# A change to a kernel

A Trainium2 kernel in Tile for eight cores. Each change is traced through the code before it is run; then its result is given, and at the end why.

## The inputs

From the reference program:

~~~python
D_MODEL = 1024
BATCH = 1
SEQ = 1024
DEPTH = 1
CHUNK = 64
RET_HEADS = 4
RET_QK_DIM = 256
RET_V_DIM = 256
RET_QK = RET_HEADS * RET_QK_DIM
RET_V = RET_HEADS * RET_V_DIM
POOL_WINDOWS = (2, 4, 8, 16)
POOL_GROUPS = 4
POOL_GROUP_DIM = 256
POOL_WIDTH = POOL_GROUPS * POOL_GROUP_DIM
N_BRANCH = 2
IN_WIDTH = 2 * RET_QK + 2 * RET_V + POOL_WIDTH + N_BRANCH * D_MODEL
D_FF = 2816
ROPE_BASE = 10000.0
NORM_EPS = 1e-6
FFN_RES_WEIGHT = 0.5
kernel_name = "hybrid_retention_pool_macaron"
_drawn_inputs = setup_float32
def setup_float32(seed: int = 0) -> dict:
    key = jax.random.key(0)
    ks = jax.random.split(key, 20)
    f32 = jnp.float32
    def nrm(k, shape, fan_in):
        return jax.random.normal(k, shape, f32) * (fan_in ** -0.5)
    def gain(k, shape):
        return 1.0 + 0.02 * jax.random.normal(k, shape, f32)
    return {
        "x": jax.random.normal(ks[0], (BATCH, SEQ, D_MODEL), f32),
        "norm_ffn1": gain(ks[1], (DEPTH, D_MODEL)),
        "ffn1_w_in": nrm(ks[2], (DEPTH, D_MODEL, 2 * D_FF), D_MODEL),
        "ffn1_w_out": nrm(ks[3], (DEPTH, D_FF, D_MODEL), D_FF),
        "norm_mix": gain(ks[4], (DEPTH, D_MODEL)),
        "w_in": nrm(ks[5], (DEPTH, D_MODEL, IN_WIDTH), D_MODEL),
        "gate_bias": 0.02 * jax.random.normal(ks[6], (DEPTH, N_BRANCH, D_MODEL), f32),
        "pool_w": nrm(ks[7], (DEPTH, POOL_GROUPS, POOL_GROUP_DIM, POOL_GROUP_DIM), POOL_GROUP_DIM),
        "pool_scale": gain(ks[8], (DEPTH, POOL_WIDTH)),
        "w_ret_up": nrm(ks[9], (DEPTH, RET_V, D_MODEL), RET_V),
        "w_pool_up": nrm(ks[10], (DEPTH, POOL_WIDTH, D_MODEL), POOL_WIDTH),
        "w_out": nrm(ks[11], (DEPTH, D_MODEL, D_MODEL), D_MODEL),
        "norm_ffn2": gain(ks[12], (DEPTH, D_MODEL)),
        "ffn2_w_in": nrm(ks[13], (DEPTH, D_MODEL, 2 * D_FF), D_MODEL),
        "ffn2_w_out": nrm(ks[14], (DEPTH, D_FF, D_MODEL), D_FF),
        "norm_final": gain(ks[15], (D_MODEL,)),
    }
def setup_float32(seed=0):
    import zlib
    import numpy as np
    out = dict(_drawn_inputs(seed))
    spreads = {}
    factors = {'norm_ffn1': 5.562,
     'norm_mix': 3.919,
     'gate_bias': 8.0,
     'pool_scale': 20.9,
     'norm_ffn2': 21.38,
     'norm_final': 8.187}
    for name, (base, spread) in spreads.items():
        noise = np.random.default_rng([zlib.crc32(name.encode()), seed]).standard_normal(out[name].shape)
        drawn = base * np.exp(spread * noise) if base else spread * noise
        out[name] = __import__('jax').numpy.asarray(drawn.astype(out[name].dtype))
    for name, factor in factors.items():
        out[name] = (out[name] * factor).astype(out[name].dtype)
    return out
def setup_inputs():
    return {k: jnp.asarray(v).astype(jnp.bfloat16) for k, v in setup_float32(0).items()}
~~~

## The kernel

This version passes the check below. Parts that the changes do not touch are left out, as marked.

~~~python
import math
import ml_dtypes
import numpy as np
from concourse import bass, mybir
from concourse.libnrt import PhysicalAddress, logical_to_physical_core_id
from concourse.replica_groups import get_dma_mask_from_physical
BF = mybir.dt.bfloat16
F32 = mybir.dt.float32
ACT = mybir.ActivationFunctionType
ALU = mybir.AluOpType
ENG = mybir.EngineType
D = 1024
T = 256
P = 128
FF = 2816
FH = FF // 2
NJ = FH // P
KD = D // P
EPS = 1e-6
GROUPS = [list(range(8))]
W1_GROUPS = ((0, 1), (2, 3), (4, 5), (6, 7), (8, 9, 10))
def input_shard_spec():
    return {
        "x": (None, ("core_a", "core_b"), None),
        "ffn1_w_out": (None, "hbm", None),
        "ffn2_w_out": (None, "hbm", None),
        "gate_bias": (None, None, "hbm"),
        "pool_w": (None, "hbm", None, None),
        "pool_scale": (None, "hbm"),
        "w_ret_up": (None, None, "hbm"),
        "w_pool_up": (None, None, "hbm"),
        "w_out": (None, "hbm", None),
    }
# ... lines 34 to 67 left out
            def band(j_pos, i_pos):
                ig = 256 * t + i_pos
                cnt = np.minimum(ig + 1.0, float(win))
                v = np.where((j_pos <= i_pos) & (j_pos > i_pos - win), 1.0 / cnt, 0.0)
                return v - (j_pos == i_pos)
            jl = np.arange(P)[:, None].astype(np.float64)
            pb[r, :, g, 0:256] = band(jl, il[None, :])
            pb[r, :, g, 256:384] = band(jl + 128, il[None, 128:])
            if t > 0:
                pb[r, :, g, 384:400] = band(jl - 128, il[None, :16])
    return tabs.astype(bf), masks.astype(bf), pb.astype(bf), coef.astype(np.float32)
def kernel(tc, ins, outs):
    nc = tc.nc
    out = outs[0]
    tabs_np, masks_np, pb_np, coef_np = _tables()
    tabs_d = nc.inline_tensor(tabs_np, name="c_tabs")
    masks_d = nc.inline_tensor(masks_np, name="c_masks")
    pb_d = nc.inline_tensor(pb_np, name="c_pb")
    coef_d = nc.inline_tensor(coef_np, name="c_coef")
    V, S, PE, G = nc.vector, nc.scalar, nc.tensor, nc.gpsimd
    with (
        tc.tile_pool(name="wts", bufs=1) as wp,
        tc.tile_pool(name="cst", bufs=1) as cp,
        tc.tile_pool(name="per", bufs=1) as pp,
        tc.tile_pool(name="wrk", bufs=2) as kp,
        tc.tile_pool(name="ps", bufs=1, space=bass.MemoryType.PSUM) as psp,
        tc.tile_pool(name="dr", bufs=1, space=bass.MemoryType.DRAM) as dp,
        tc.manual_schedule(engines={ENG.PE, ENG.SP, ENG.Activation, ENG.DVE, ENG.Pool}),
    ):
        def acc():
            return psp.tile([P, 512], F32, name="acc", tag="acc", bufs=6)
        def trp():
            return psp.tile([P, 8, P], BF, name="trp", tag="trp", bufs=2)
        rx = {}
        for nm, shape in (
            ("f1_0", [P, D]), ("f1_1", [P, D]),
            ("st0", [P, D]), ("st1", [P, D]), ("st2", [P, D]),
            ("ph", [P, 512]),
            ("pl", [P, 4, T]), ("rt", [P, 4, T]),
        ):
            rx[nm] = pp.tile(shape, BF, name="rx_" + nm)
        rx["fin0"] = dp.tile([3, P, 2, 512], BF, name="rx_fin0")
        rx["near"] = pp.tile([P, 3, 258], F32, name="rx_near")
        rx["far"] = pp.tile([P, 4, 258], F32, name="rx_far")
        xin = pp.tile([P, 2, D], BF, name="xin", tag="xth")
        xsrc = ins["x"][0].rearrange("(b p) d -> p b d", p=P)
        nc.sync.dma_start(out=xin[:, 0], in_=xsrc[:, 0])
        pid_sp = nc.sync.partition_id()
        wsp = nc.sync.snap(pid_sp % 2)
        ident = cp.tile([P, P], BF, name="ident")
        vec0 = cp.tile([8, P], BF, name="vec0")
        vec = cp.tile([40, P], BF, name="vec")
        vrow = lambda nm, pat, **k: ins[nm][:].rearrange(pat, **k)
        S.dma_start(out=vec0[:], in_=vrow("norm_ffn1", "o (c p) -> (o c) p", p=P))
        S.dma_start(out=xin[:, 1], in_=xsrc[:, 1])
        ones = cp.tile([P, P], BF, name="ones")
        V.memset(ones[:], 1.0)
        G.affine_select(
            out=ident[:], in_=ones[:], pattern=[[-1, P]], compare_op=ALU.is_equal, fill=0.0,
            base=0, channel_multiplier=1,
        )
        V.memset(vec[0:8], 0.0)
        marker = cp.tile([1, 2], F32, name="marker")
        def mark():
            return G.memset(marker[:], 0.0)
        def after(load, trigger):
            tc.add_manual_dep(
                load.ins, trigger.ins.name,
                mybir.DependencyInfo(mybir.DependencyClass.Sync, mybir.DependencyReason.DATA),
                reason="the exchange goes first",
            )
        w1g = {}
        w2t = []
        def load_w1(name, gi, tag, halves=(0, 1), split=(1, 1)):
            src = ins[name][0].rearrange("(c p) f -> p c f", p=P)
            js = W1_GROUPS[gi]
            n = len(js) * P
            if halves[0] == 0:
                w1g[gi] = wp.tile([P, 2, KD, n], BF, name=f"w1_{gi}", tag=tag)
            t = w1g[gi]
# ... lines 148 to 156 left out
        def load_ffn_out(name, parts=((0, 0, 6), (1, 0, 5))):
            src = ins[name][0].rearrange("(c p) d -> p c d", p=P)
            dmas = []
            for gi, a, b in parts:
                if a == 0:
                    w2t[gi:gi + 1] = [wp.tile([P, (6, 5)[gi], D], BF, name=f"w2_{gi}", tag=f"w2_{gi}")]
                for n, off in enumerate((wsp * (-512) + 512, wsp * 512)):
                    dmas.append(nc.sync.dma_start(
                        out=w2t[gi][:, a:b, n * 512:(n + 1) * 512],
                        in_=src[:, gi * 6 + a:gi * 6 + b, bass.ds(off, 512)],
                    ))
            return dmas[0]
        wsec = {}
        wis = ins["w_in"][0].rearrange("(c p) (s e) -> p c s e", p=P, e=512)
        def load_sec(nm, sec, tag, split=1):
            wsec[nm] = wp.tile([P, KD, 512], BF, name="ws_" + nm, tag=tag)
            step = KD // split
            return [nc.sync.dma_start(
                out=wsec[nm][:, k:k + step].unsqueeze(2), in_=wis[:, k:k + step, bass.ds(wsp + sec, 1), :]
            ) for k in range(0, KD, step)][0]
        wup = {}
        def load_up(nm, key, tag):
            t = wp.tile([P, 2, 4, 512], BF, name="wu_" + nm, tag=tag)
            src = ins[key][0].rearrange("(h c p) e -> p h c e", h=2, p=P)
            dma = nc.sync.dma_start(out=t[:, 0:1], in_=src[:, bass.ds(wsp, 1)])
            nc.sync.dma_start(out=t[:, 1:2], in_=src[:, bass.ds(wsp * (-1) + 1, 1)])
            wup[nm] = t
            return dma
        for gi in range(5):
            load_w1("ffn1_w_in", gi, f"A{gi}", split=((2, 2), (2, 1))[gi] if gi < 2 else (1, 1))
        w2s = ins["ffn1_w_out"][0].rearrange("(c p) d -> p c d", p=P)
        for gi in range(2):
            w2t.append(wp.tile([P, (6, 5)[gi], D], BF, name=f"w2_{gi}", tag=f"w2_{gi}"))
        for n in range(2):
            cs = slice(n * 512, (n + 1) * 512)
            for a, b in ((0, 6), (6, 11)) if n == 0 else ((0, 6), (6, 9), (9, 11)):
                gi = a // 6
                nc.sync.dma_start(out=w2t[gi][:, a - gi * 6:b - gi * 6, cs], in_=w2s[:, a:b, cs])
        load_sec("v", 4, "Bv")
        nc.sync.dma_start(out=vec[8:16], in_=vrow("norm_mix", "o (c p) -> (o c) p", p=P))
        nc.sync.dma_start(out=vec[16:24], in_=vrow("norm_ffn2", "o (c p) -> (o c) p", p=P))
        nc.sync.dma_start(out=vec[24:32], in_=vrow("gate_bias", "o b (c p) -> (o b c) p", p=P))
        nc.sync.dma_start(out=vec[32:36], in_=vrow("pool_scale", "o (c p) -> (o c) p", p=P))
        tabs = cp.tile([P, 2, 2, 2, T], BF, name="tabs")
        masks = cp.tile([P, 2, 384], BF, name="masks")
        pb = cp.tile([P, 2, 400], BF, name="pb")
        coef = cp.tile([P, 8], F32, name="coef")
        def load_tables(pairs):
            dmas = []
            for dst, src in pairs:
                letters = " ".join("abcdefg"[: len(dst.shape)])
                dmas.append(nc.sync.dma_start(
                    out=dst,
                    in_=src[bass.ds(pid_sp, 1)].rearrange(f"o {letters} -> (o a) {letters[2:]}"),
                ))
            return dmas[0]
        gfin = cp.tile([P, D], BF, name="gfin")
        negh = cp.tile([P, 4], F32, name="negh")
        V.memset(negh[:], -0.5)
        inv256 = cp.tile([P, 1], BF, name="inv256")
        warm = cp.tile([P, 512], BF, name="warm")
        V.memset(warm[:], 0.0)
        V.memset(inv256[:], 1.0 / 256.0)
        V.memset(rx["near"][:], 0.0)
        V.memset(rx["far"][:], 0.0)
        S.activation(cp.tile([1, 1], BF, name="tabl")[:], warm[0:1, 0:1], ACT.Silu)
        NSEM = 12
        with tc.collective(
            replica_groups=GROUPS,
            shared_outs=[t[:] for t in rx.values()],
            sems=NSEM,
        ) as cc:
            sems = list(cc.sems)
            nxt = [0]
            def route(arm, dst_logical):
                ph = logical_to_physical_core_id(dst_logical, arm.node_id_4)
                pa = PhysicalAddress.from_phys(ph)
                return pa, get_dma_mask_from_physical(arm.pa.phys, ph)
            def take_sem():
                nxt[0] += 1
                return sems[nxt[0] - 1]
            ring = [take_sem() for _ in range(4)]
            turn = [0]
            def pair_send(dst, src):
                sem = ring[turn[0] % 4]
                turn[0] += 1
                for arm in tc.SwitchCoreId([ENG.Pool], n=128):
                    pa, mask = route(arm, arm.logical ^ 1)
                    cc.remote_dma(
                        dst, src, remote_sem=sem, pid=pa.pnc, routing_id=pa.rid,
                        dma_engine_mask=mask,
                    )
                return lambda: cc.wait_inc(sem, 16, acquire=[dst], expected_ns=0)
            gT = cp.tile([P, 40], F32, name="gT")
            hbias = cp.tile([P, 8], F32, name="hbias")
            def new_ss():
                return kp.tile([P, 4], F32, name="ss", tag="ss", bufs=4)
            def square(h, n, ss):
                junk = kp.tile([P, 512], BF, name="junk", tag="b16", bufs=4)
                S.activation(
                    junk[:], h[:, n * 512:(n + 1) * 512], ACT.Square,
                    scale=1.0 / 32.0, accum_out=ss[:, n:n + 1],
                )
            def square_v(src, init, dst):
                junk = kp.tile([P, 512], BF, name="junk", tag="b16", bufs=4)
                n = src.shape[1]
                V.tensor_tensor_reduce(
                    junk[:, 0:n], src, src, 1.0 / 1024.0, init, ALU.mult, ALU.add, dst
                )
            def inv_pow(ss):
                G.tensor_tensor(ss[:, 3:4], ss[:, 2:3], negh[:, 0:1], ALU.pow)
            def scale(h, ss, nv=640):
                un = kp.tile([P, D], BF, name="un", tag="un", bufs=1)
                V.tensor_scalar(un[:, 0:nv], h[:, 0:nv], ss[:, 3:4], None, ALU.mult)
                S.activation(un[:, nv:D], h[:, nv:D], ACT.Copy, scale=ss[:, 3:4])
                return un
            def norm_T(un, b, goff, uT, nact=3):
                bs = slice(b * P, (b + 1) * P)
                for q in range(2):
                    pt = trp()
                    for c in range(4):
                        PE.transpose(pt[:, c, :], un[:, (q * 4 + c) * P:(q * 4 + c + 1) * P], ident[:])
                    if q == 0:
# ... lines 280 to 282 left out
                        )
                    else:
                        for c in range(nact):
                            S.activation(uT[:, 4 + c, bs], pt[:, c, :], ACT.Copy,
                                         scale=gT[:, goff + 4 + c:goff + 5 + c])
                        for c in range(nact, 4):
                            V.tensor_scalar(uT[:, 4 + c, bs], pt[:, c, :], gT[:, goff + 4 + c:goff + 5 + c],
                                            None, ALU.mult)
            def ffn_half(ps, uT, j, half, t0, n, ks=range(KD), off=0, first=True):
                gi = next(i for i, g in enumerate(W1_GROUPS) if j in g)
                jo = (j - W1_GROUPS[gi][0]) * P
                for k in ks:
                    PE.matmul(
                        ps[:, half * 256 + off:half * 256 + off + n],
                        lhsT=w1g[gi][:, half, k, jo:jo + P],
                        rhs=uT[:, k, t0:t0 + n],
                        start=first and k == 0, stop=k == KD - 1,
                    )
            def ffn_gate(ps, t0, n, rb):
                sg = kp.tile([P, 256], BF, name="sg", tag="sg", bufs=2)
                if rb is None:
                    S.activation(sg[:, 0:n], ps[:, 0:n], ACT.Silu)
                else:
                    gs = kp.tile([P, 256], F32, name="gs", tag="f32t", bufs=3)
                    V.tensor_tensor(gs[:, 0:n], ps[:, 0:n], rb[:, t0:t0 + n], ALU.mult)
                    S.activation(sg[:, 0:n], gs[:, 0:n], ACT.Silu)
                return sg
            def ffn_act(ps, sg, actT, j, t0, n):
                V.tensor_tensor(actT[:, j, t0:t0 + n], sg[:, 0:n], ps[:, 256:256 + n], ALU.mult)
            def ffn_in(uT, actT, js, t0, n, rb=None):
                late = []
                for j in js:
                    ps = acc()
                    for half in range(2):
                        ffn_half(ps, uT, j, half, t0, n)
                    late.append((ps, ffn_gate(ps, t0, n, rb), actT, j, t0, n))
                    if rb is None or len(late) > 1:
                        ffn_act(*late.pop(0))
                for args in late:
                    ffn_act(*args)
            def out_mm(lhs, rhs, nk, b, n, ps=None, ks=None):
                bs = slice(b * P, (b + 1) * P)
                ns = slice(n * 512, (n + 1) * 512)
                ps = ps or acc()
                for k in ks or range(nk):
                    PE.matmul(ps[:], lhsT=lhs[:, k, bs], rhs=rhs(k, ns), start=k == 0, stop=k == nk - 1)
                return ps
            def out_evac(ps, n, b, res, hl, sb, whole=False, r=None, late=None):
                ns = slice(n * 512, (n + 1) * 512)
                if r is None:
                    S.copy(sb[:, ns], ps[:])
                else:
                    S.activation(sb[:, ns], ps[:], ACT.Copy, scale=r[:, 3:4])
                half = 0.5 if r is None else r[:, 0:1]
                def add():
                    V.scalar_tensor_tensor(hl[:, ns], ps[:], half, res[:, ns], ALU.mult, ALU.add)
                if late is None:
                    add()
                else:
                    late.append(add)
                if not whole:
# ... lines 344 to 346 left out
            def combine_a(hl, b, ss):
                for n in range(2):
                    ns = slice(n * 512, (n + 1) * 512)
                    V.scalar_tensor_tensor(hl[:, ns], rx[f"f1_{b}"][:, ns], 0.5, hl[:, ns], ALU.mult, ALU.add)
                    square(hl, n, ss)
            def combine(hl, b, n, ss):
                ns = slice(n * 512, (n + 1) * 512)
                V.scalar_tensor_tensor(hl[:, ns], rx[f"f1_{b}"][:, ns], 0.5, hl[:, ns], ALU.mult, ALU.add)
                if n == 0:
                    square(hl, 0, ss)
                else:
                    V.tensor_scalar(ss[:, 1:2], ss[:, 0:1], EPS, None, ALU.add)
                    square_v(hl[:, ns], ss[:, 1:2], ss[:, 2:3])
                    inv_pow(ss)
            def sendbuf():
                return kp.tile([P, D], BF, name="sb", tag="sb", bufs=2)
            w2k = lambda k, ns: w2t[0][:, k, ns] if k < 6 else w2t[1][:, k - 6, ns]
            wps = acc()
            def warm_up(n):
                for i in range(n):
                    PE.matmul(wps[:], lhsT=warm[:, 0:P], rhs=warm[:], start=True, stop=True)
            warm_up(4)
            xss = [cp.tile([P, 4], F32, name=f"xss{b}") for b in range(2)]
            uT1 = pp.tile([P, KD, T], BF, name="uT1", tag="uT", bufs=2)
            def x_T(b, mid=None):
                pts = []
                for cs in ((0, 1, 2), (3, 4, 5), (6, 7)):
                    pt = acc()[:].rearrange("p (a b) -> p a b", a=4)
                    for i, c in enumerate(cs):
                        PE.matmul(pt[:, i, :], lhsT=xin[:, b, c * P:(c + 1) * P], rhs=ident[:], start=True, stop=True)
                    pts.append(pt)
                    if mid:
                        mid()
                        mid = None
                return pts
            def x_evac(b, pts):
                bs = slice(b * P, (b + 1) * P)
                def evac(pt, i, c, n):
                    V.tensor_tensor(
                        uT1[:, c:c + n, bs], pt[:, i:i + n, :],
                        gT[:, c:c + n].unsqueeze(2).to_broadcast([P, n, P]), ALU.mult,
                    )
                evac(pts[0], 0, 0, 1)
                evac(pts[0], 1, 1, 2)
                for i in range(3):
                    S.activation(uT1[:, 3 + i, bs], pts[1][:, i, :], ACT.Copy, scale=gT[:, 3 + i:4 + i])
                evac(pts[2], 0, 6, 2)
            def gain_T():
                vt = trp()
                PE.transpose(vt[:, 0, 0:8], vec0[:], ident[0:8, 0:8])
                V.tensor_copy(gT[:, 0:8], vt[:, 0, 0:8])
# ... lines 398 to 406 left out
            for b in range(2):
                dg = kp.tile([P, 512], BF, name="dg", tag="b16", bufs=4)[:, 0:P]
                V.tensor_scalar(dg, ident[:], xss[b][:, 3:4], None, ALU.mult)
                dgs.append(dg)
            actT = pp.tile([P, NJ, T], BF, name="actT1", tag="actT", bufs=1)
# ... lines 412 to 421 left out
            for b in range(2):
                PE.matmul(psr[:, b * P:(b + 1) * P], lhsT=ones[:], rhs=dgs[b], start=True, stop=True)
            rb = pp.tile([P, T], F32, name="rb", tag="tb1")
            V.tensor_copy(rb[:], psr[:, 0:T])
# ... lines 426 to 443 left out
            h1 = [pp.tile([P, D], F32, name=f"h1_{b}", tag=f"h{b}", bufs=1) for b in range(2)]
            uT2 = pp.tile([P, KD, T], BF, name="uT2", tag="uT", bufs=2)
            qT = pp.tile([P, 4, T], BF, name="qT")
            kT = pp.tile([P, 4, T], BF, name="kT", tag="ta")
            vtok = [pp.tile([P, 512], BF, name=f"vtok{b}") for b in range(2)]
            ptok = [pp.tile([P, 512], BF, name=f"ptok{b}") for b in range(2)]
# ... lines 450 to 478 left out
            poolw = pp.tile([P, 4, T], BF, name="poolw", tag="xth")
# ... lines 480 to 483 left out
            for wait in arrive:
                wait()
            def rope_mm(nm, b, ps=None, cs=range(4)):
                bs = slice(b * P, (b + 1) * P)
                ps = ps or acc()
                for c in cs:
                    for k in range(KD):
                        PE.matmul(
                            ps[:, c * P:(c + 1) * P], lhsT=wsec[nm][:, k, c * P:(c + 1) * P],
                            rhs=uT2[:, k, bs], start=k == 0, stop=k == KD - 1,
                        )
                return ps
            def rope(ps, which, dst, b):
                bs = slice(b * P, (b + 1) * P)
                pv = ps[:].rearrange("p (h f t) -> p h f t", h=2, f=2)
                A = kp.tile([P, 2, 2, P], F32, name="ropeA", tag="f32t", bufs=3)
                B = kp.tile([P, 2, 2, P], F32, name="ropeB", tag="f32t", bufs=3)
                cb = tabs[:, which, 0, :, bs].unsqueeze(2).to_broadcast([P, 2, 2, P])
                sbn = tabs[:, which, 1, :, bs].unsqueeze(2).to_broadcast([P, 2, 2, P])
                V.tensor_tensor(A[:], pv, cb, ALU.mult)
                V.tensor_tensor(B[:], pv, sbn, ALU.mult)
                dv = dst[:, :, bs].rearrange("p (h f) t -> p h f t", f=2)
                V.tensor_tensor(dv[:, :, 0], A[:, :, 0], B[:, :, 1], ALU.subtract)
                V.tensor_tensor(dv[:, :, 1], A[:, :, 1], B[:, :, 0], ALU.add)
            def tok_mm(nm, b, ps=None, ks=range(KD)):
                bs = slice(b * P, (b + 1) * P)
                ps = ps or acc()
                for k in ks:
                    PE.matmul(ps[:], lhsT=uT2[:, k, bs], rhs=wsec[nm][:, k, :], start=k == 0, stop=k == KD - 1)
                return ps
            ktok = []
            def k_tok(b):
                pt = trp()
                for c in range(4):
                    PE.transpose(pt[:, c, :], kT[:, c, b * P:(b + 1) * P], ident[:])
                kt = pp.tile([P, 4, P], BF, name=f"ktok{b}")
                V.tensor_copy(kt[:], pt[:, 0:4, :])
                ktok.append(kt)
# ... lines 522 to 527 left out
            S.copy(ptok[0][:], psp0[:])
            psk = rope_mm("k", 0, cs=range(2))
            norm_T(un, 1, 8, uT2, 4)
            rope_mm("k", 0, psk, cs=(2, 3))
            rope(psk, 1, kT, 0)
            rope(rope_mm("k", 1), 1, kT, 1)
            S.copy(vtok[1][:], tok_mm("v", 1)[:])
            k_tok(0)
            k_tok(1)
            st_sem, ph_sem = take_sem(), take_sem()
            S.copy(ptok[1][:], tok_mm("p", 1)[:])
            for arm in tc.SwitchCoreId([ENG.Pool], n=128):
                base, r = arm.logical - arm.logical % 8, arm.logical % 8
                pa, mask = route(arm, base + (r + 2) % 8)
                cc.remote_dma(
                    rx["ph"][:], ptok[1][:], remote_sem=ph_sem, pid=pa.pnc,
                    routing_id=pa.rid, dma_engine_mask=mask,
                )
            sts = pp.tile([P, 2, 2, T], BF, name="sts", tag="tb0")
# ... lines 547 to 557 left out
            for arm in tc.SwitchCoreId([ENG.Pool], n=128):
                base, r = arm.logical - arm.logical % 8, arm.logical % 8
                cnt = 0
                for d in range(3):
                    pa, mask = route(arm, base + (r + 2 * (d + 1)) % 8)
                    cc.remote_dma(
                        rx[f"st{d}"][:], stv, remote_sem=st_sem, pid=pa.pnc,
                        routing_id=pa.rid, dma_engine_mask=mask,
                    )
                    src_ph = logical_to_physical_core_id(base + (r - 2 * (d + 1)) % 8, arm.node_id_4)
                    cnt += bin(get_dma_mask_from_physical(src_ph, arm.pa.phys)).count("1")
                counts.add(cnt)
            (cnt,) = counts
            after(load_sec("b", 12, "A1"), mark())
            load_up("pl", "w_pool_up", "A2")
            load_up("rt", "w_ret_up", "A3")
            cc.wait_inc(st_sem, cnt, acquire=[rx[f"st{d}"][:] for d in range(3)], expected_ns=0)
            for arm in tc.SwitchCoreId([ENG.Pool], n=128):
                base, r = arm.logical - arm.logical % 8, arm.logical % 8
                src_ph = logical_to_physical_core_id(base + (r - 2) % 8, arm.node_id_4)
                cnt = bin(get_dma_mask_from_physical(src_ph, arm.pa.phys)).count("1")
                cc.wait_inc(ph_sem, cnt, acquire=[rx["ph"][:]])
            ssum = pp.tile([P, 2, 2, T], BF, name="ssum", tag="tb1")
            def prefix_a(h):
                hs = slice(h * 512, (h + 1) * 512)
                stf = kp.tile([P, 512], F32, name="stf", tag="f32t", bufs=3)
                S.activation(stf[:], rx["st0"][:, hs], ACT.Copy, scale=coef[:, h:h + 1])
                return stf
            def prefix(h, stf):
                hs = slice(h * 512, (h + 1) * 512)
                V.scalar_tensor_tensor(stf[:], rx["st1"][:, hs], coef[:, 2 + h:3 + h], stf[:], ALU.mult, ALU.add)
                V.scalar_tensor_tensor(
                    ssum[:, h].rearrange("p a b -> p (a b)"), rx["st2"][:, hs], coef[:, 4 + h:5 + h], stf[:],
                    ALU.mult, ALU.add,
                )
            rope(rope_mm("q", 0), 0, qT, 0)
            rope(rope_mm("q", 1), 0, qT, 1)
            sgT = pp.tile([P, 4, T], BF, name="sgT")
            def sec_g(c2):
                ps = acc()
                for ci in range(2):
                    c = c2 * 2 + ci
                    for k in range(KD):
                        PE.matmul(
                            ps[:, ci * T:(ci + 1) * T], lhsT=wsec["g"][:, k, c * P:(c + 1) * P],
                            rhs=uT2[:, k, :], start=k == 0, stop=k == KD - 1,
                        )
                S.activation(sgT[:, c2 * 2:c2 * 2 + 2, :].rearrange("p a b -> p (a b)"), ps[:], ACT.Silu)
# ... lines 606 to 609 left out
            for g in range(2):
                ps = acc()
                for c in range(2):
                    cs = slice(g * 256 + c * P, g * 256 + (c + 1) * P)
                    o = c * T
                    PE.matmul(ps[:, o:o + T], lhsT=ptok[0][:, cs], rhs=pb[:, g, 0:256], start=True, stop=False)
                    PE.matmul(ps[:, o + P:o + T], lhsT=ptok[1][:, cs], rhs=pb[:, g, 256:384], start=False, stop=False)
                    PE.matmul(ps[:, o:o + 16], lhsT=rx["ph"][:, cs], rhs=pb[:, g, 384:400], start=False, stop=True)
                pd = kp.tile([P, 2, T], BF, name="pooled", tag="b16", bufs=4)
                S.copy(pd[:].rearrange("p a b -> p (a b)"), ps[:])
                pooled.append(pd)
            th = pp.tile([P, 4, 2, T], BF, name="th", tag="xth")
            def gates(cs, b, ps=None, brs=(0, 1)):
                bs = slice(b * P, (b + 1) * P)
                ps = ps or acc()
                for ci, c in enumerate(cs):
                    for br in brs:
                        nm = "ab"[br]
                        o = (ci * 2 + br) * P
                        for k in range(KD):
# ... lines 630 to 632 left out
                            )
                for ci, c in enumerate(cs):
                    for br in brs:
                        o = (ci * 2 + br) * P
                        S.activation(
                            th[:, c, br, bs], ps[:, o:o + P], ACT.Tanh,
                            bias=hbias[:, br * 4 + c:br * 4 + c + 1], scale=0.5,
                        )
            sc = []
            for h in range(2):
# ... lines 643 to 649 left out
                s = pp.tile([P, 384], BF, name=f"sc{h}")
# ... lines 651 to 654 left out
            poolT = pp.tile([P, 4, T], BF, name="poolT")
# ... lines 656 to 666 left out
            wo = wp.tile([P, 4, D], BF, name="wo", tag="A4")
# ... lines 668 to 672 left out
            retT = pp.tile([P, 4, T], BF, name="retT")
            gates((0,), 0)
            sqs, rgs = [], []
            for h in range(2):
                ps = acc()
                for e in range(2):
                    es = slice(h * T + e * P, h * T + (e + 1) * P)
                    o = e * T
                    PE.matmul(ps[:, o:o + T], lhsT=vtok[0][:, es], rhs=sc[h][:, 0:256], start=True, stop=False)
                    PE.matmul(ps[:, o + P:o + T], lhsT=vtok[1][:, es], rhs=sc[h][:, 256:384], start=False, stop=False)
                    for dc in range(2):
                        PE.matmul(ps[:, o:o + T], lhsT=ssum[:, h, dc, e * P:(e + 1) * P],
                                  rhs=qT[:, h * 2 + dc, :], start=False, stop=dc == 1)
                sq = kp.tile([P, 512], BF, name="sq", tag="b16", bufs=4)
                S.activation(sq[:], ps[:], ACT.Square)
                rg = kp.tile([P, 2, T], F32, name="rg", tag="f32t", bufs=3)
# ... lines 689 to 700 left out
            rss = kp.tile([P, 8], F32, name="rss", bufs=1)
            V.tensor_scalar(rss[:, 0:4], p2[:, 0:4], EPS, None, ALU.add)
            G.tensor_tensor(rss[:, 4:8], rss[:, 0:4], negh[:], ALU.pow)
            diag = kp.tile([P, 4, P], BF, name="diag", tag="b16", bufs=4)
# ... lines 705 to 708 left out
            rb = acc()
            PE.matmul(rb[:], lhsT=ones[:], rhs=diag[:].rearrange("p a b -> p (a b)"), start=True, stop=True)
            for h in range(2):
                V.tensor_tensor(
# ... lines 713 to 716 left out
            mT = pp.tile([P, 4, T], BF, name="mT", tag="ta")
            h2 = h1
            def up(ps, ci, c2, b, br, nm, loc, ks):
                bs = slice(b * P, (b + 1) * P)
                c = c2 * 2 + ci
                o = ci * 256 + br * P
                for k in ks:
                    src = loc if k < 4 else rx[nm]
                    PE.matmul(
                        ps[:, o:o + P], lhsT=wup[nm][:, k // 4, k % 4, c * P:(c + 1) * P],
                        rhs=src[:, k % 4, bs], start=k == 0, stop=k == 7,
                    )
            def rt_part(b, c2, ci, ks):
                up(ups[b, c2], ci, c2, b, 0, "rt", retT, ks)
            def merge(ps, c2, b):
                bs = slice(b * P, (b + 1) * P)
                mt = kp.tile([P, 2, 2, P], BF, name="mt", tag="b16", bufs=4)
                V.scalar_tensor_tensor(
                    mt[:], th[:, c2 * 2:c2 * 2 + 2, :, bs], 1.0,
                    ps[:].rearrange("p (a b t) -> p a b t", a=2, b=2), ALU.add, ALU.mult,
                )
                V.tensor_tensor(mT[:, c2 * 2:c2 * 2 + 2, bs], mt[:, :, 0], mt[:, :, 1], ALU.add)
            def merge_one(ps, c, b):
                bs, o = slice(b * P, (b + 1) * P), (c % 2) * 256
                mt = kp.tile([P, 4, P], BF, name="mt1", tag="b16", bufs=4)[:, 0:2]
                V.scalar_tensor_tensor(
                    mt, th[:, c, :, bs], 1.0, ps[:, o:o + 256].rearrange("p (b t) -> p b t", b=2),
                    ALU.add, ALU.mult,
                )
                V.tensor_tensor(mT[:, c, bs], mt[:, 0], mt[:, 1], ALU.add)
# ... lines 747 to 752 left out
            def pl_part(b, parts=((0, 0), (0, 1), (1, 0), (1, 1))):
                for c2, ci in parts:
                    if ci == 0 or (b, c2) == (1, 1):
                        ups[b, c2] = acc()
                        ups[b, c2, ci] = ups[b, c2]
                    up(ups[b, c2], ci, c2, b, 1, "pl", poolT, range(8))
# ... lines 759 to 771 left out
            for n in range(2):
                out_mm(mT, wok, 4, 0, n, ps=pss[n], ks=(2, 3))
                wait = out_evac(pss[n], n, 0, h1[0], h2[0], sb, True)
            after(load_w1("ffn2_w_in", 2, w1_tags[2]), mark())
            load_w1("ffn2_w_in", 3, w1_tags[3])
# ... lines 777 to 795 left out
            uT3 = pp.tile([P, KD, T], BF, name="uT3", tag="uT", bufs=2)
            norm_T(un, 0, 16, uT3)
            sb = sendbuf()
            for n in range(2):
                out_mm(mT, wok, 4, 1, n, ps=pss[n], ks=(2, 3))
                wait = out_evac(pss[n], n, 1, h1[1], h2[1], sb, True)
            after(load_w1("ffn2_w_in", 4, w1_tags[4], (1,)), mark())
            load_ffn_out("ffn2_w_out", ((0, 0, 6),))
            for n, off in enumerate((wsp * (-512) + 512, wsp * 512)):
                nc.sync.dma_start(
                    out=gfin[:, n * 512:(n + 1) * 512],
                    in_=ins["norm_final"][bass.ds(off, 512)].partition_broadcast(P),
                )
            wait()
            actT2 = pp.tile([P, NJ, T], BF, name="actT2", tag="actT", bufs=1)
# ... lines 811 to 818 left out
            h3 = [pp.tile([P, D], F32, name="h3_0", tag="xth"), pp.tile([P, 512], F32, name="h3_1", tag="ta")]
# ... lines 820 to 823 left out
            fin = pp.tile([P, 2, 512], BF, name="fin", tag="tb0")
            ov = out[0].rearrange("(t b p) d -> b p t d", p=P, b=2)
            ob = out[0].rearrange("(t b p) d -> b t p d", p=P, b=2)
            def fin_send(src, dst, acq):
                sem = take_sem()
                for arm in tc.SwitchCoreId([ENG.Pool], n=128):
                    base, r = arm.logical - arm.logical % 8, arm.logical % 8
                    if r >= 2:
                        pa, mask = route(arm, base)
                        cc.remote_dma(
                            dst((r >> 1) - 1, r & 1), src, remote_sem=sem, pid=pa.pnc,
                            routing_id=pa.rid, dma_engine_mask=mask,
                        )
                    elif r == 0:
                        cc.wait_inc(sem, arrivals(arm, base, range(2, 8)), acquire=[acq])
            def arrivals(arm, base, senders):
                n = 0
                for c in senders:
                    sp = logical_to_physical_core_id(base + c, arm.node_id_4)
                    n += bin(get_dma_mask_from_physical(sp, arm.pa.phys)).count("1")
                return n
            def final_piece(b, c0, n, hg, sq):
                cs = slice(c0, c0 + n)
                V.scalar_tensor_tensor(h3[b][:, cs], rx[f"f1_{b}"][:, cs], 0.5, h3[b][:, cs], ALU.mult, ALU.add)
                sq(h3[b][:, cs])
                V.tensor_tensor(hg[:, c0 % 512:c0 % 512 + n], h3[b][:, cs], gfin[:, cs], ALU.mult)
            def sq_act(dst):
                def f(src):
                    n = src.shape[1]
                    junk = kp.tile([P, 512], BF, name="junk", tag="b16", bufs=4)
                    S.activation(junk[:, 0:n], src, ACT.Square, scale=1.0 / 32.0, accum_out=dst)
                return f
            def final_mm(b, c0, n):
                ps = acc()
                for k in range(NJ):
                    PE.matmul(ps[:, 0:n], lhsT=actT2[:, k, b * P:(b + 1) * P], rhs=w2k(k, slice(c0, c0 + n)),
                              start=k == 0, stop=k == NJ - 1)
                return ps
            def final_out(b, c0, n, sb, keep=True):
                cs = slice(c0, c0 + n)
                ps = final_mm(b, c0, n)
                S.copy(sb[:, cs], ps[:, 0:n])
                if keep:
                    V.scalar_tensor_tensor(h3[b][:, cs], ps[:, 0:n], 0.5, h3[b][:, cs], ALU.mult, ALU.add)
                c1 = (c0 + 512) % 1024
                wait = pair_send(rx[f"f1_{b}"][:, c1:c1 + n], sb[:, cs])
                sent = mark()
                wait()
                return sent
            def new_hg():
                return [kp.tile([P, 512], F32, name="hg", tag="f32t", bufs=3) for n in range(2)]
            sb = sendbuf()
            for n in range(2):
                final_out(0, n * 512, 512, sb)
            ffn_in(uT3, actT2, range(0, 4), P, P)
            ss, hg = new_ss(), new_hg()
            final_piece(0, 512, 512, hg[1], lambda h: square_v(h, EPS, ss[:, 0:1]))
            final_piece(0, 0, 512, hg[0], lambda h: square_v(h, ss[:, 0:1], ss[:, 2:3]))
            inv_pow(ss)
            V.tensor_scalar(fin[:, 0], hg[0][:], ss[:, 3:4], None, ALU.mult)
            S.activation(fin[:, 1], hg[1][:], ACT.Copy, scale=ss[:, 3:4])
            fin_send(fin[:, 1, :], lambda t, w: rx["fin0"][t, :, w, :], rx["fin0"][:])
            after(nc.sync.dma_start(out=ov[0, :, 0, 0:512], in_=fin[:, 1]), mark())
            nc.sync.dma_start(out=ov[0, :, 0, 512:1024], in_=fin[:, 0])
            with tc.If(pid_sp < 1):
                nc.sync.dma_start(out=ob[0, 1], in_=rx["fin0"][0].rearrange("p a c -> p (a c)"))
            ffn_in(uT3, actT2, range(4, NJ), P, P)
            S.activation(marker[:, 1:2], negh[0:1, 0:1], ACT.Sqrt, scale=-1.0)
            finu = pp.tile([P, 258], F32, name="finu", tag="tb1")
            fss = (finu[:, 0:1], finu[:, 257:258])
            fbf = finu[:, 1:257].bitcast(BF)
            near, far, read = [take_sem() for _ in range(3)], take_sem(), take_sem()
            def own_send(part):
                cs = ((slice(65, 193)), slice(0, 65), slice(193, 258))[part]
                last = part == 2
                for arm in tc.SwitchCoreId([ENG.Pool], n=128):
                    base, r = arm.logical - arm.logical % 8, arm.logical % 8
                    if r >= 1:
                        pa, mask = route(arm, base)
                        dst = rx["near"][:, r - 1, cs] if r < 4 else rx["far"][:, r - 4, cs]
                        cc.remote_dma(
                            dst, finu[:, cs], remote_sem=near[last * min(r, 2)] if r < 4 else far, pid=pa.pnc,
                            routing_id=pa.rid, dma_engine_mask=mask, local_sem=read,
                        )
                    elif part == 1:
                        cc.wait_inc(near[0], 2 * arrivals(arm, base, range(1, 4)), acquire=[rx["near"][:, :, 0:193]])
                    elif part == 2:
                        for i, c in enumerate((range(1, 2), range(2, 4))):
                            cc.wait_inc(near[1 + i], arrivals(arm, base, c),
                                        acquire=[rx["near"][:, c[0] - 1:c[-1], 193:258]])
            sb = sendbuf()
            for c0, n in ((0, 384), (384, 128)):
                sent = final_out(1, c0, n, sb, keep=False)
            for t in (1, 2):
                with tc.If(pid_sp < 1):
                    after(
                        nc.sync.dma_start(out=ob[0, 1 + t], in_=rx["fin0"][t].rearrange("p a c -> p (a c)")), sent
                    )
            h3o = h3[1]
            rxo = rx["f1_1"]
            sx = kp.tile([P, 16], F32, name="sx", bufs=1)
            def own(a, b, src, whole):
                V.scalar_tensor_tensor(h3o[:, a:b], src, 0.5, h3o[:, a:b], ALU.mult, ALU.add)
                if whole is not None:
                    sq_act(whole)(h3o[:, a:b])
                    V.tensor_tensor(fbf[:, a:b], h3o[:, a:b], gfin[:, 512 + a:512 + b], ALU.mult)
            def add(a, b, src):
                V.scalar_tensor_tensor(h3o[:, a:b], src, 0.5, h3o[:, a:b], ALU.mult, ALU.add)
            def gain(a, b):
                V.tensor_tensor(fbf[:, a:b], h3o[:, a:b], gfin[:, 512 + a:512 + b], ALU.mult)
            psa = final_mm(1, 640, 256)
            add(0, 384, rxo[:, 512:896])
            add(384, 512, rxo[:, 896:1024])
            add(128, 384, psa[:, 0:256])
            psb = final_mm(1, 512, 128)
            psc = final_mm(1, 896, 128)
            gain(128, 384)
            own_send(0)
            add(0, 128, psb[:, 0:128])
            sq_act(fss[0])(h3o[:, 0:384])
            gain(0, 128)
            own_send(1)
            add(384, 512, psc[:, 0:128])
            sq_act(fss[1])(h3o[:, 384:512])
            gain(384, 512)
            own_send(2)
            ot = wp.tile([P, 4, D], BF, name="ot", tag="A0")
            def norm_out(t, w, src, eng, a=0, b=512):
                dst = ot[:, t, w * 512 + a:w * 512 + b]
                src = src[:, a:b]
                if eng is V:
                    V.tensor_scalar(dst, src, sx[:, 12 + t:13 + t], None, ALU.mult)
                else:
                    S.activation(dst, src, ACT.Copy, scale=sx[:, 12 + t:13 + t])
            n32 = rx["near"]
            V.scalar_tensor_tensor(sx[:, 0:1], fss[0], EPS, fss[1], ALU.add, ALU.add)
            V.tensor_tensor(sx[:, 0:1], sx[:, 0:1], n32[:, 0, 0:1], ALU.add)
            V.scalar_tensor_tensor(sx[:, 1:2], n32[:, 1, 0:1], EPS, n32[:, 2, 0:1], ALU.add, ALU.add)
            S.activation(sx[:, 8:9], n32[:, 0, 257:258], ACT.Sqrt, bias=sx[:, 0:1])
            V.reciprocal(sx[:, 12:13], sx[:, 8:9])
            V.scalar_tensor_tensor(
                sx[:, 9:10], n32[:, 1, 257:258], sx[:, 1:2], n32[:, 2, 257:258], ALU.add, ALU.add
            )
            S.activation(sx[:, 9:10], sx[:, 9:10], ACT.Sqrt)
            for arm in tc.SwitchCoreId([ENG.Pool], n=128):
                base, r = arm.logical - arm.logical % 8, arm.logical % 8
                if r == 0:
                    cc.wait_inc(far, 3 * arrivals(arm, base, range(4, 8)), acquire=[rx["far"][:]])
                else:
                    pa, mask = route(arm, base)
                    cc.wait_inc(
                        read, 3 * bin(mask).count("1"), acquire_for_writing=[finu[:]], block_collective=True,
                    )
            f32 = rx["far"]
            pair = sx[:, 4:8].rearrange("p (t w) -> p t w", w=2)
            norm_out(0, 0, fbf, V)
            V.tensor_tensor(sx[:, 4:8], f32[:, :, 0], f32[:, :, 257], ALU.add)
            norm_out(0, 1, rx["near"][:, 0, 1:257].bitcast(BF), V)
            V.scalar_tensor_tensor(sx[:, 10:12], pair[:, :, 0], EPS, pair[:, :, 1], ALU.add, ALU.add)
            S.activation(sx[:, 10:12], sx[:, 10:12], ACT.Sqrt)
            V.reciprocal(sx[:, 13:14], sx[:, 9:10])
            nb = [rx["near"][:, i, 1:257].bitcast(BF) for i in range(3)]
            fb = [rx["far"][:, i, 1:257].bitcast(BF) for i in range(4)]
            norm_out(1, 0, nb[1], V)
            V.reciprocal(sx[:, 14:16], sx[:, 10:12])
            norm_out(1, 1, nb[2], S, 0, 256)
            norm_out(1, 1, nb[2], V, 256, 512)
            norm_out(2, 0, fb[0], S, 0, 256)
            norm_out(2, 1, fb[1], V)
            norm_out(2, 0, fb[0], V, 256, 512)
            norm_out(3, 1, fb[3], S, 0, 256)
            norm_out(3, 0, fb[2], V)
            norm_out(3, 1, fb[3], V, 256, 512)
            with tc.If(pid_sp < 1):
                nc.sync.dma_start(out=ov[1, :, 0, 0:512], in_=ot[:, 0, 0:512])
                nc.sync.dma_start(out=ov[1, :, 0, 512:1024], in_=ot[:, 0, 512:1024])
                nc.sync.dma_start(out=ov[1, :, 1, 0:512], in_=ot[:, 1, 0:512])
                nc.sync.dma_start(out=ov[1, :, 1, 512:1024], in_=ot[:, 1, 512:1024])
                nc.sync.dma_start(out=ov[1, :, 2], in_=ot[:, 2])
                nc.sync.dma_start(out=ov[1, :, 3], in_=ot[:, 3])
~~~

## The check

Each version is built for the chip and then run in the instruction-level simulator with its race detector on. The run must end, and the outputs must be finite and agree with the reference within bounds. A version can fail by a data race, a semaphore race, a deadlock, NaN or inf, wrong values, a read of memory that it has not written, or a refusal by the build. The simulator fills memory that was never written with NaN and refuses most reads of bytes that still belong to an earlier tile. Tile gives a tile its slot at its first write; tiles of one tag take their slots in the order in which the code first writes them, while other ready work may be reordered; a deadlock over slots is found when the kernel is built.

## Change 1, to the kernel above

~~~diff
--- before.py
+++ after.py
@@ -220,7 +220,7 @@
         V.memset(rx["near"][:], 0.0)
         V.memset(rx["far"][:], 0.0)
         S.activation(cp.tile([1, 1], BF, name="tabl")[:], warm[0:1, 0:1], ACT.Silu)
-        NSEM = 12
+        NSEM = 10
         with tc.collective(
             replica_groups=GROUPS,
             shared_outs=[t[:] for t in rx.values()],
@@ -235,10 +235,10 @@
             def take_sem():
                 nxt[0] += 1
                 return sems[nxt[0] - 1]
-            ring = [take_sem() for _ in range(4)]
+            ring = [take_sem() for _ in range(3)]
             turn = [0]
             def pair_send(dst, src):
-                sem = ring[turn[0] % 4]
+                sem = ring[turn[0] % 3]
                 turn[0] += 1
                 for arm in tc.SwitchCoreId([ENG.Pool], n=128):
                     pa, mask = route(arm, arm.logical ^ 1)
@@ -892,7 +892,7 @@
             finu = pp.tile([P, 258], F32, name="finu", tag="tb1")
             fss = (finu[:, 0:1], finu[:, 257:258])
             fbf = finu[:, 1:257].bitcast(BF)
-            near, far, read = [take_sem() for _ in range(3)], take_sem(), take_sem()
+            near, far = [take_sem() for _ in range(3)], take_sem()
             def own_send(part):
                 cs = ((slice(65, 193)), slice(0, 65), slice(193, 258))[part]
                 last = part == 2
@@ -903,7 +903,7 @@
                         dst = rx["near"][:, r - 1, cs] if r < 4 else rx["far"][:, r - 4, cs]
                         cc.remote_dma(
                             dst, finu[:, cs], remote_sem=near[last * min(r, 2)] if r < 4 else far, pid=pa.pnc,
-                            routing_id=pa.rid, dma_engine_mask=mask, local_sem=read,
+                            routing_id=pa.rid, dma_engine_mask=mask,
                         )
                     elif part == 1:
                         cc.wait_inc(near[0], 2 * arrivals(arm, base, range(1, 4)), acquire=[rx["near"][:, :, 0:193]])
@@ -969,11 +969,6 @@
                 base, r = arm.logical - arm.logical % 8, arm.logical % 8
                 if r == 0:
                     cc.wait_inc(far, 3 * arrivals(arm, base, range(4, 8)), acquire=[rx["far"][:]])
-                else:
-                    pa, mask = route(arm, base)
-                    cc.wait_inc(
-                        read, 3 * bin(mask).count("1"), acquire_for_writing=[finu[:]], block_collective=True,
-                    )
             f32 = rx["far"]
             pair = sx[:, 4:8].rearrange("p (t w) -> p t w", w=2)
             norm_out(0, 0, fbf, V)
~~~

### Trace

1. The hunks, in order.
- `NSEM` goes from 12 to 10, so `cc.sems` has 10 entries.
- `ring` goes from four semaphores to three, and `pair_send` picks `ring[turn[0] % 3]`. This touches every exchange with the core `arm.logical ^ 1`.
- `read` is no longer taken.
- `own_send` loses `local_sem=read`. Its source is `finu`, its destinations `rx["near"]` and `rx["far"]`.
- The `else` arm that waited on `read`, with `acquire_for_writing=[finu[:]]` and `block_collective=True`, is gone.
- No pool tag, PSUM bank, shape or slice changes.

2. Does `sems[nxt[0] - 1]` run off the end? The printed takers are now: ring 3, `st_sem` and `ph_sem` making 5, one `fin_send` call making 6, `near` three making 9, and `far` making 10. The old count was 4 + 2 + 1 + 3 + 1 + 1 = 12, equal to the old `NSEM`, which leaves no room for a taker in the lines left out. The last index is 9 of 10 entries, so the indexing fits.

3. Does dropping `read` let `finu` be overwritten while a DMA still reads it? The writes to `finu` are the `fss` accumulations and the `gain` products.
- Part 0 sends columns 65:193 after `gain(128, 384)`. In bf16 elements, 128:384 occupies fp32 columns 1+64 to 1+192, which is exactly 65:193.
- Part 1 sends 0:65: `fss[0]` and `gain(0, 128)`, columns 0 and 1:65.
- Part 2 sends 193:258: `gain(384, 512)` and `fss[1]`, columns 193:257 and 257.
The pieces are disjoint, and each is written before its own send. Afterwards `norm_out(0, 0, fbf, V)` and the first `sx` operation only read `finu`. Tag `tb1` has no printed later tile. No later writer needs the removed wait.

4. Does core 0 lose a wait with that block? Its `near` waits remain in `own_send(1)` and `own_send(2)`, and its `far` wait remains in the last arm. `near[0]` still takes two pieces from each of cores 1 to 3, and `far` three pieces from each of cores 4 to 7, as `2 * arrivals(...)` and `3 * arrivals(...)` say. The removed wait was on the senders only. `fin_send` and `pair_send` already call `cc.remote_dma` without a `local_sem`, so the operand form exists in this kernel. An arm with no call also exists already: `fin_send` does nothing at r = 1. These hunks leave nothing open in the printed code.

5. Now the ring. What keeps two uses of one semaphore apart? `pair_send` issues a remote DMA that raises the partner's semaphore and returns a lambda; the wait happens only when that lambda is called: `return lambda: cc.wait_inc(sem, 16, acquire=[dst], expected_ns=0)`. With three slots, sends 0 and 3 share `ring[0]`, sends 1 and 4 share `ring[1]`, and sends 2 and 5 share `ring[2]`.

For wait k to be met only by send k, it is enough that the partner does not issue send k+3 until this core has passed wait k. The partner learns that only from a later send j of this core. In program order, wait k must therefore precede send j, and wait j must precede send k+3. The partner's own wait k proves only that this core issued send k, not that this core waited.

6. Test this on the tail, which is printed. `final_out` calls `pair_send`, then `mark()`, then `wait()`, so send and wait alternate. Let the first final send be k. Wait k precedes send k+1, and wait k+1 precedes send k+2, so send k+3 is ordered after wait k. Here three slots suffice; so would two.

7. Test it on the mixer output. The b = 0 loop binds `wait` and the b = 1 loop rebinds it. The b = 0 data must have arrived before `norm_T(un, 0, 16, uT3)`, which comes ahead of the b = 1 sends, so the two whole-row exchanges appear to alternate. The call of the b = 0 wait is left out. The b = 1 wait is the printed `wait()` before `actT2`. No four are open at once here.

8. Test it on the first FFN. The calls to `out_evac` for it, and the pair_send lines in `out_evac`, are left out. What is printed: `out_evac` has the branch `if not whole:`, `combine` takes one half n of one block b, and `for wait in arrive: wait()` drains a list of pending waits. Halves are thus sent separately, two per block, four for b = 0, 1: sends 0, 1, 2, 3. The waits are collected rather than called at each send.

Run the two plausible orders with slots 0, 1, 2, 0.
- All four sent, then drained: send 3 goes out on `ring[0]` before wait 0 is reached. The first wait, for 16 on `ring[0]`, can be met by increments of sends 0 and 3 mixed.
- Block by block: send 0, send 1, wait 0, wait 1, send 2, send 3, then the drain. The condition for k = 0 needs j with wait 0 before send j, so j is 2 or more, and wait j before send 3, so j is 0 or 1. No j exists. A partner running ahead can post send 3 while this core has not passed wait 0.

With four slots the second order closes: send 4 comes after wait 2, and wait 0 precedes send 2.

9. Could DMA ordering save it? The Trainium skill's DMA page says completion across the SDMA engines is not ordered, and warns that two DMAs in flight on one semaphore let a wait pass before the first has landed, because the second's early increments fill the count. A strongly ordered write orders increments on one engine only. Engines finished with both sends can supply two each while another still owes its first. Wait 0 would then release a combine that reads `rx["f1_0"]` half landed. The first effect is a semaphore wait that different increments can satisfy.

10. Could the state exchange order the pair? It sends to `(r + 2 * (d + 1)) % 8`, cores of the same parity, never to r ^ 1, and it comes after `arrive` is drained. It does not help sends 0 to 3. The `rx["pl"]` and `rx["rt"]` sends are left out and are not judged.

11. Weighing. The semaphore count fits, and the removed `read` wait guards no later write. The three-slot ring fits the alternating exchanges but not four half-block sends whose waits are gathered in `arrive`. The uncertainty is the omitted order of waits in the first FFN: full alternation there would make the version pass. The forecast is a semaphore race at the first FFN's exchange, where the fourth send reuses `ring[0]`.

Verdict before the run: it fails with a semaphore race (chance of passing: 25 in 100).

### Result

The version failed with a semaphore race.

~~~text
concourse.bass_interp.WorkerRaceCondition: Worker process crashed during simulation: 1 (exit code 1), 2 (exit code 1), 3 (exit code 1), 4 (exit code 1), 5 (exit code 1), 6 (exit code 1), 7 (exit code 1), 8 (exit code 1)
Worker 1 raised bass_rust.SemaphoreRace: core 1 (I-1074) increments semaphore 101:collective_0_88 from 16 to 32 and is ordered neither after DVE (I-11008)'s wait for it >= 16 nor after core 1 (I-540) (incremented it to 16), which that wait counted: on hardware it may land first and be what that wait saw instead.
(The other workers' errors are in this exception's `raised`, and on stderr.)
~~~

## Trying a fix

Step 8 found it: with slots 0, 1, 2, 0, core 1's I-1074 raises semaphore 101 from 16 to 32, likely send 3, unordered after I-540's increment to 16 and DVE I-11008's wait for 16. The repair needs a fourth slot, hence `NSEM = 11`.

~~~diff
--- before.py
+++ after.py
@@ -221,5 +221,5 @@
         V.memset(rx["far"][:], 0.0)
         S.activation(cp.tile([1, 1], BF, name="tabl")[:], warm[0:1, 0:1], ACT.Silu)
-        NSEM = 10
+        NSEM = 11
         with tc.collective(
             replica_groups=GROUPS,
@@ -236,8 +236,8 @@
                 nxt[0] += 1
                 return sems[nxt[0] - 1]
-            ring = [take_sem() for _ in range(3)]
+            ring = [take_sem() for _ in range(4)]
             turn = [0]
             def pair_send(dst, src):
-                sem = ring[turn[0] % 3]
+                sem = ring[turn[0] % 4]
                 turn[0] += 1
                 for arm in tc.SwitchCoreId([ENG.Pool], n=128):
~~~

The ring regains the reuse distance of the passing kernel. The takers are 4 + 2 + 1 + 3 + 1 = 11, which `NSEM` matches. The change still drops `read` and its Pool wait, saving one semaphore. The remaining risk is a fault hidden by the first: the sends of `finu` no longer report their reads on `read`. No later write of `finu` is printed, and `fin_send` already works without `local_sem`, so passing is likely. Chance of passing: 86 in 100.

The patched version passed the check.

The run confirms that four slots with `NSEM = 11` pass, `read` still dropped; the patched version was not run on a chip. The patch cures the fault by moving each reuse one exchange later. It gives up the shorter ring, one of the two semaphores the change saved. "likely send 3" is a guess at left-out call sites. The patched version differs from the passing kernel only in the dropped `read`, with its wait, and in `NSEM`, so its run tests that drop alone.

## Why change 1 failed

The deciding rule comes from the message: a later increment must be ordered after the wait, or after the increment that the wait counted. The wait sits on the reader of `dst`, not on the `wait_inc` call. Before the change, `% 4` left one more exchange between two uses of a slot, and that supplied the order. The patch shows that the distance decides; which exchange the message names, and which chain orders it with four slots, stand in left-out lines.

On a chip (not run), nothing printed shows the later copy overtaking one issued 534 ids earlier, though the message says it may land first.

The trace in hindsight. The forecast was right; the search in step 8 for a j ordering `ring[0]`'s reuse decided it.

Step 5, "the wait happens only when that lambda is called", is false: the lambda only declares, and the reader waits.

Step 6, "Here three slots suffice; so would two", is false, and so is its "Wait k precedes send k+1". Of the buffers that the four final sends k to k+3 fill, a core reads `rx["f1_0"]` only in `final_piece`, after its own sends k and k+1, and `rx["f1_1"]` only after its own send k+3. Nothing the partner consumes before k+2 or k+3 was sent after this core's read k. Step 6 thus cleared a second likely race (not run), which the patched version's fourth slot avoids.

Steps 7 and 8 rest on left-out lines, and both place the waits at the lambda calls, as step 5 does. Step 11 repeats the error of step 6 in "The three-slot ring fits the alternating exchanges", and its "full alternation there would make the version pass" is false too: calling the lambdas in turn orders nothing, and the reuse among the final sends would remain.

To carry over. When a ring of exchange semaphores shrinks, find for each reuse a chain that orders the later increment after the first use's reader, such as a message sent after that reader and consumed before the reusing send, or one that orders it after the increments that the reader's wait counted. In pair exchanges such as these, without `block_collective=True`, place each wait at the reader of the acquired buffer, not at the `wait_inc` call.
